# Extending the pairwise fast-multiply scheme of the down projection to an eighth k-pair in its second column pass

A Trainium2 kernel in Tile, reviewed for correctness before it was run.

## The reference

~~~python
import jax, jax.numpy as jnp
from jax import lax
import numpy as np
D_MODEL = 2048
BATCH = 1
SEQ = 256
DEPTH = 2
MIX_WIDTH = D_MODEL
RET_HEADS = 4
RET_QK_DIM = D_MODEL // 8
RET_V_DIM = D_MODEL // 8
RET_WIDTH = RET_HEADS * RET_V_DIM
RET_CHUNK = 256
MOBA_HEADS = 8
MOBA_HEAD_DIM = D_MODEL // 16
MOBA_WIDTH = MOBA_HEADS * MOBA_HEAD_DIM
MOBA_BLOCK = 256
MOBA_TOPK = 3
MOBA_QUERY_CHUNK = 16
D_FF = 11 * D_MODEL // 4
CONV_WIDTH = 3
NORM_EPS = 1e-6
NEG_INF = -1e30
IN_SIZES = (RET_HEADS * RET_QK_DIM, RET_HEADS * RET_QK_DIM, RET_WIDTH, RET_WIDTH,
            MOBA_WIDTH, MOBA_WIDTH, MOBA_WIDTH)
IN_COLS = sum(IN_SIZES)
IN_SPLITS = tuple(int(v) for v in np.cumsum(IN_SIZES)[:-1])
kernel_name = "hybrid_retention_moba_convffn"
def rms_norm(x, g):
    xf = x.astype(jnp.float32)
    y = xf * lax.rsqrt(jnp.mean(xf * xf, axis=-1, keepdims=True) + NORM_EPS)
    return (y * g.astype(jnp.float32)).astype(x.dtype)
def pad_to_multiple(a, axis, mult):
    pad = (-a.shape[axis]) % mult
    if pad == 0:
        return a
    widths = [(0, 0)] * a.ndim
    widths[axis] = (0, pad)
    return jnp.pad(a, widths)
def retention_log_decay():
    gamma = 1.0 - 2.0 ** (-5.0 - jnp.arange(RET_HEADS, dtype=jnp.float32))
    return jnp.log(gamma)
def chunkwise_retention(q, k, v):
    B, H, S, dk = q.shape
    dv = v.shape[-1]
    C = RET_CHUNK
    N = S // C
    dt = q.dtype
    log_g = retention_log_decay()
    i = jnp.arange(C, dtype=jnp.float32)
    diff = i[:, None] - i[None, :]
    inner_decay = jnp.where(diff >= 0, jnp.exp(log_g[:, None, None] * jnp.maximum(diff, 0.0)), 0.0)
    q_decay = jnp.exp(log_g[:, None] * (i + 1.0))
    k_decay = jnp.exp(log_g[:, None] * (C - 1.0 - i))
    chunk_decay = jnp.exp(log_g * C)
    qc = q.reshape(B, H, N, C, dk)
    kc = k.reshape(B, H, N, C, dk) * (dk ** -0.5)
    vc = v.reshape(B, H, N, C, dv)
    scores = jnp.einsum('bhncd,bhnsd->bhncs', qc, kc) * inner_decay[:, None].astype(dt)
    inner = jnp.einsum('bhncs,bhnse->bhnce', scores, vc)
    chunk_kv = jnp.einsum('bhnsd,bhnse->nbhde', kc * k_decay[:, None, :, None].astype(dt), vc)
    cdec = chunk_decay[:, None, None].astype(dt)
    def step(state, kv):
        return state * cdec + kv, state
    _, states = lax.scan(step, jnp.zeros((B, H, dk, dv), dt), chunk_kv)
    cross = jnp.einsum('bhncd,nbhde->bhnce', qc, states) * q_decay[:, None, :, None].astype(dt)
    return (inner + cross).reshape(B, H, S, dv)
def alibi_slopes(n):
    return 2.0 ** (-8.0 * (jnp.arange(n, dtype=jnp.float32) + 1.0) / n)
def moba_attention(q, k, v):
    B, H, S, dh = q.shape
    L = MOBA_BLOCK
    NB = S // L
    Qc = MOBA_QUERY_CHUNK
    NC = S // Qc
    top_k = min(MOBA_TOPK, NB)
    scale = dh ** -0.5
    kb = k.reshape(B, H, NB, L, dh)
    vb = v.reshape(B, H, NB, L, dh)
    k_mean = jnp.mean(kb.astype(jnp.float32), axis=3)
    gate = jnp.einsum('bhsd,bhnd->bhsn', q.astype(jnp.float32), k_mean)
    own_block = jnp.arange(S) // L
    fully_past = jnp.arange(NB)[None, :] < own_block[:, None]
    gate = jnp.where(fully_past, gate, -jnp.inf)
    _, sel = lax.top_k(gate, top_k)
    slopes = alibi_slopes(H)
    qs = jnp.moveaxis(q.reshape(B, H, NC, Qc, dh), 2, 0)
    sels = jnp.moveaxis(sel.reshape(B, H, NC, Qc, top_k), 2, 0)
    b_ix = jnp.arange(B)[:, None, None, None]
    h_ix = jnp.arange(H)[None, :, None, None]
    key_off = jnp.arange(L)
    def attend(args):
        c, q_c, sel_c = args
        t = c * Qc + jnp.arange(Qc)
        blk = (c * Qc) // L
        k_own = lax.dynamic_index_in_dim(kb, blk, axis=2, keepdims=False)
        v_own = lax.dynamic_index_in_dim(vb, blk, axis=2, keepdims=False)
        k_sel = kb[b_ix, h_ix, sel_c]
        v_sel = vb[b_ix, h_ix, sel_c]
        dist_own = (t[:, None] - (blk * L + key_off)[None, :]).astype(jnp.float32)
        dist_sel = (t[:, None, None] - (sel_c[..., None] * L + key_off)).astype(jnp.float32)
        logit_own = jnp.einsum('bhqd,bhld->bhql', q_c, k_own).astype(jnp.float32) * scale
        logit_sel = jnp.einsum('bhqd,bhqkld->bhqkl', q_c, k_sel).astype(jnp.float32) * scale
        logit_own = jnp.where(dist_own >= 0, logit_own - slopes[:, None, None] * dist_own, NEG_INF)
        valid = (sel_c < blk)[..., None]
        logit_sel = jnp.where(valid, logit_sel - slopes[:, None, None, None] * dist_sel, NEG_INF)
        logits = jnp.concatenate([logit_own, logit_sel.reshape(B, H, Qc, top_k * L)], axis=-1)
        p = jax.nn.softmax(logits, axis=-1).astype(v.dtype)
        out = (jnp.einsum('bhql,bhld->bhqd', p[..., :L], v_own)
               + jnp.einsum('bhqkl,bhqkld->bhqd', p[..., L:].reshape(B, H, Qc, top_k, L), v_sel))
        return out
    out = lax.map(attend, (jnp.arange(NC), qs, sels))
    return jnp.moveaxis(out, 0, 2).reshape(B, H, S, dh)
def to_heads(a, n_heads):
    B, S, _ = a.shape
    return a.reshape(B, S, n_heads, -1).transpose(0, 2, 1, 3)
def hybrid_mixer(h, w_in, ret_norm_g, q_norm_g, k_norm_g, w_out):
    B, S, _ = h.shape
    proj = h @ w_in
    rq, rk, rv, rg, mq, mk, mv = jnp.split(proj, IN_SPLITS, axis=-1)
    y_r = chunkwise_retention(pad_to_multiple(to_heads(rq, RET_HEADS), 2, RET_CHUNK),
                              pad_to_multiple(to_heads(rk, RET_HEADS), 2, RET_CHUNK),
                              pad_to_multiple(to_heads(rv, RET_HEADS), 2, RET_CHUNK))[:, :, :S]
    y_r = rms_norm(y_r.transpose(0, 2, 1, 3), ret_norm_g)
    y_r = y_r.reshape(B, S, RET_WIDTH) * jax.nn.silu(rg)
    qm = rms_norm(to_heads(mq, MOBA_HEADS), q_norm_g)
    km = rms_norm(to_heads(mk, MOBA_HEADS), k_norm_g)
    vm = to_heads(mv, MOBA_HEADS)
    y_m = moba_attention(pad_to_multiple(qm, 2, MOBA_BLOCK),
                         pad_to_multiple(km, 2, MOBA_BLOCK),
                         pad_to_multiple(vm, 2, MOBA_BLOCK))[:, :, :S]
    y_m = y_m.transpose(0, 2, 1, 3).reshape(B, S, MOBA_WIDTH)
    return jnp.concatenate([y_r, y_m], axis=-1) @ w_out
def conv_ffn(h, w_gate, w_up, conv_w, conv_b, w_down):
    S = h.shape[1]
    a = h @ w_gate
    a_pad = jnp.pad(a, ((0, 0), (CONV_WIDTH - 1, 0), (0, 0)))
    conv = conv_b
    for j in range(CONV_WIDTH):
        conv = conv + conv_w[j] * a_pad[:, j:j + S]
    return (jax.nn.silu(conv) * (h @ w_up)) @ w_down
def setup_inputs(seed: int = 0) -> dict:
    key = jax.random.key(seed)
    ks = jax.random.split(key, 13)
    nrm = jax.random.normal
    f32 = jnp.float32
    return {
        "x": nrm(ks[0], (BATCH, SEQ, D_MODEL), f32),
        "ln1_g": 1.0 + 0.02 * nrm(ks[1], (DEPTH, D_MODEL), f32),
        "w_in": nrm(ks[2], (DEPTH, D_MODEL, IN_COLS), f32) * D_MODEL ** -0.5,
        "ret_norm_g": 1.0 + 0.02 * nrm(ks[3], (DEPTH, RET_HEADS, RET_V_DIM), f32),
        "q_norm_g": 1.0 + 0.02 * nrm(ks[4], (DEPTH, MOBA_HEAD_DIM), f32),
        "k_norm_g": 1.0 + 0.02 * nrm(ks[5], (DEPTH, MOBA_HEAD_DIM), f32),
        "w_out": nrm(ks[6], (DEPTH, MIX_WIDTH, D_MODEL), f32) * MIX_WIDTH ** -0.5,
        "ln2_g": 1.0 + 0.02 * nrm(ks[7], (DEPTH, D_MODEL), f32),
        "w_gate": nrm(ks[8], (DEPTH, D_MODEL, D_FF), f32) * D_MODEL ** -0.5,
        "w_up": nrm(ks[9], (DEPTH, D_MODEL, D_FF), f32) * D_MODEL ** -0.5,
        "conv_w": nrm(ks[10], (DEPTH, CONV_WIDTH, D_FF), f32) * CONV_WIDTH ** -0.5,
        "conv_b": 0.02 * nrm(ks[11], (DEPTH, D_FF), f32),
        "w_down": nrm(ks[12], (DEPTH, D_FF, D_MODEL), f32) * D_FF ** -0.5,
    }
def reference(x, ln1_g, w_in, ret_norm_g, q_norm_g, k_norm_g, w_out, ln2_g, w_gate, w_up, conv_w, conv_b, w_down):
    for l in range(DEPTH):
        h = rms_norm(x, ln1_g[l])
        x = x + hybrid_mixer(h, w_in[l], ret_norm_g[l], q_norm_g[l], k_norm_g[l], w_out[l])
        h = rms_norm(x, ln2_g[l])
        x = x + conv_ffn(h, w_gate[l], w_up[l], conv_w[l], conv_b[l], w_down[l])
    return x
_drawn_inputs = setup_inputs
def setup_inputs(seed=0):
    import zlib
    import numpy as np
    out = dict(_drawn_inputs(seed))
    spreads = {}
    factors = {'ret_norm_g': 4.688, 'q_norm_g': 8.0, 'k_norm_g': 8.0, 'ln2_g': 2.71, 'conv_b': 3.916}
    for name, (base, spread) in spreads.items():
        noise = np.random.default_rng([zlib.crc32(name.encode()), seed]).standard_normal(out[name].shape)
        drawn = base * np.exp(spread * noise) if base else spread * noise
        out[name] = __import__('jax').numpy.asarray(drawn.astype(out[name].dtype))
    for name, factor in factors.items():
        out[name] = (out[name] * factor).astype(out[name].dtype)
    return out
~~~

## The kernel before

This version passed the check below.

~~~python
from contextlib import ExitStack
import numpy as np
import concourse.bass as bass
import concourse.tile as tile
from concourse import mybir
from concourse.masks import make_identity
from concourse._compat import with_exitstack
F32 = mybir.dt.float32
F32R = mybir.dt.float32r
AF = mybir.ActivationFunctionType
OP = mybir.AluOpType
AX = mybir.AxisListType
P = 128
S = 256
D = 2048
L = 2
KD = D // P
IN_COLS = 7168
RH, RDK = 4, 256
MH, MDH = 8, 128
FF = 5632
KF = FF // P
NC = 512
UK = 2
EPS = 1e-6
MASKED = -2.56e32
@with_exitstack
def trunk(ctx, tc, x, ln1_g, w_in, ret_norm_g, q_norm_g, k_norm_g, w_out, ln2_g,
          w_gate, w_up, conv_w, conv_b, w_down, decay, dneg, out):
    nc = tc.nc
    pe, act, dve, pool = nc.tensor, nc.scalar, nc.vector, nc.gpsimd
    xin = x[0].rearrange("(a p) d -> p a d", p=P)
    xout = out[0].rearrange("(a p) d -> p a d", p=P)
    const = ctx.enter_context(tc.tile_pool(name="const", bufs=1))
    wpool = ctx.enter_context(tc.tile_pool(name="wpool", bufs=3))
    tmp = ctx.enter_context(tc.tile_pool(name="tmp", bufs=2))
    psum = ctx.enter_context(tc.tile_pool(name="psum", bufs=8, space=bass.MemoryType.PSUM))
    ctx.enter_context(tc.manual_schedule())
    def bank():
        return psum.tile([P, 512], F32, tag="bank", name="bank")
    def f(ap):
        return ap.bitcast(F32)
    def split(hi, lo, src, scale=None):
        if scale is None:
            act.activation(hi, src, AF.Copy)
            dve.tensor_tensor(lo, src, f(hi), op=OP.subtract)
        else:
            act.activation(hi, src, AF.Copy, scale=scale)
            dve.scalar_tensor_tensor(lo, src, scale, f(hi), op0=OP.mult, op1=OP.subtract)
    def split_all(parts):
        for hi, lo, src, scale in parts:
            act.activation(hi, src, AF.Copy, scale=scale)
        for hi, lo, src, scale in parts:
            dve.scalar_tensor_tensor(lo, src, scale, f(hi), op0=OP.mult, op1=OP.subtract)
    def mm3(o, a_hi, a_lo, b_hi, b_lo, first, last, **kw):
        pe.matmul(o, a_hi, b_hi, start=first, stop=False, **kw)
        pe.matmul(o, a_hi, b_lo, start=False, stop=False, **kw)
        pe.matmul(o, a_lo, b_hi, start=False, stop=last, **kw)
    xs = const.tile([P, 2, D], F32, name="xs")
    ident = const.tile([P, P], F32, name="ident")
    make_identity(nc, ident)
    staging = tc.tile_pool(name="staging", bufs=1)
    stage = staging.__enter__().tile([P, 6, P], F32, name="stage")
    rows = [[] for _ in range(6)]
    def put(t, ap, q):
        n = ap.shape[0]
        at = sum(r for r in rows[t])
        q.dma_start(stage[at:at + n, t, :], ap)
        rows[t].append(n)
        return at
    g1_at = put(0, ln1_g.rearrange("l (k p) -> (l k) p", p=P), nc.scalar)
    nc.sync.dma_start(xs[:, :, 0:S], xin[:, :, 0:S])
    g2_at = put(5, ln2_g.rearrange("l (k p) -> (l k) p", p=P), nc.gpsimd)
    gr_at = put(5, ret_norm_g.rearrange("l h (k p) -> (l h k) p", p=P), nc.gpsimd)
    gq_at = put(5, q_norm_g, nc.gpsimd)
    gk_at = put(5, k_norm_g, nc.gpsimd)
    for l in range(L):
        put(1 + 2 * l, conv_w[l, 0:2].rearrange("c (k p) -> (c k) p", p=P), nc.gpsimd)
        put(2 + 2 * l, conv_w[l, 2].rearrange("(k p) -> k p", p=P), nc.gpsimd)
        put(2 + 2 * l, conv_b[l].rearrange("(k p) -> k p", p=P), nc.gpsimd)
    par = const.tile([P, 6, P], F32, name="par")
    dn = const.tile([P, 384], F32, name="dn")
    nc.gpsimd.dma_start(dn, dneg)
    mhalf = const.tile([P, 8], F32, name="mhalf")
    pool.memset(mhalf, -0.5)
    ssx = const.tile([P, 2, 4], F32, name="ssx")
    junk = const.tile([P, NC], mybir.dt.bfloat16, name="junk")
    def params(ts):
        for t in ts:
            n = sum(rows[t])
            pt = bank()
            pe.transpose(pt[:, :n], stage[:n, t, :], ident[:n, :n])
            dve.tensor_copy(par[:, t, :n], pt[:, :n])
    def pcol(t, at):
        return par[:, t, at:at + 1]
    units = []
    loads = []
    slots = {}
    pre = {}
    now = [0]
    def later(n, fn, *a):
        slots.setdefault(now[0] + n, []).append((fn, a))
    def at_unit(i, fn, *a):
        slots.setdefault(i, []).append((fn, a))
    def chunk(w, col, kts, lhs, mode, done):
        box = {}
        n = len(kts)
        step = 1 if mode == "wm2" else UK
        for u in range(0, n, step):
            loads.append((w, kts[u][0], col, mode))
            units.append((len(loads) - 1, (), lhs, [k for _, k in kts[u:u + step]], mode,
                          box, u == 0, u + step >= n, done))
    def quads(w, col, lhs, order, extra, box, combine, done):
        total = {}
        def adds(kind):
            return {"P": "abcd", "s1": "ac", "s0": "1", "s2": "57", "s3": "b6"}[kind]
        flat = []
        at = {}
        for it in order:
            if isinstance(it, int):
                loads.append((w, it, col, "wm2"))
                flat.append(("P", it, len(loads) - 1, ()))
                continue
            kind, k1, k2 = it
            if kind == "s1":
                loads.append((w, k2, col, "wm2"))
                loads.append((w, k1, col, "wm2"))
                at[k1] = len(loads) - 1
            flat.append((kind, (k1, k2), at[k1] - (1 if kind in ("s1", "s3") else 0),
                         (at[k1], at[k1] - 1) if kind == "s2" else ()))
        for i, (kind, *_) in enumerate(flat):
            for b in adds(kind):
                total.setdefault(b, []).append(i)
        last_s = max((i for i, x in enumerate(flat) if x[0] != "P"), default=-1)
        for i, (kind, k, ld, more) in enumerate(flat):
            ends = {b: (total[b][0] == i, total[b][-1] == i) for b in adds(kind)}
            units.append((ld, more, lhs, k, kind, box, ends, i == len(flat) - 1, done))
            if i == last_s:
                at_unit(len(units) - 1, combine, box)
    hT = {}
    yT = {}
    gT = {}
    def h_of(k):
        return hT[k // 4][:, k % 4]
    def y_of(k):
        return yT["t"][:, k]
    def g_of(k):
        return gT["t"][:, k]
    def finalize(c, l, which):
        add, last = fin_acc.pop("acc", None), l == L
        cs = slice(c * NC, (c + 1) * NC)
        if add is not None:
            for t in range(2):
                dve.tensor_tensor(xs[:, t, cs], add[t], xs[:, t, cs], op=OP.add)
                if last:
                    (nc.gpsimd if c < 2 else nc.sync).dma_start(xout[:, t, cs], xs[:, t, cs])
        if last:
            return
        for t in range(2):
            act.activation(junk, xs[:, t, cs], AF.Square, accum_out=ssx[:, t, c:c + 1])
    fin_acc = {}
    def transposed(c, l, which, halves=(0, 1), banks=None):
        if halves[0] == 0:
            hT[c] = const.tile([P, 4, 2, S], F32R, tag=f"h{c}", name=f"h{c}")
        cs = c * NC
        parts = []
        def at(k):
            i = l * KD + 4 * c + k
            return (0, g1_at + i) if which == 1 else (5, g2_at + i)
        for b in halves:
            pt = (banks[b] if banks else bank()).rearrange("p (k t) -> p k t", k=2)
            for kk in range(2):
                k = 2 * b + kk
                for t in range(2):
                    pe.transpose(pt[:, kk, t * P:(t + 1) * P], xs[:, t, cs + k * P:cs + (k + 1) * P], ident)
            parts += [(hT[c][:, 2 * b + kk, 0], hT[c][:, 2 * b + kk, 1], pt[:, kk], pcol(*at(2 * b + kk)))
                      for kk in range(2)]
        split_all(parts)
    row = {}
    def row_factor():
        ms = tmp.tile([P, 2], F32, tag="ms", name="ms")
        dve.tensor_reduce(ms, ssx, axis=AX.X, op=OP.add)
        dve.tensor_scalar(ms, ms, 1.0 / D, EPS, op0=OP.mult, op1=OP.add)
        r = const.tile([P, 2], F32, tag="rstd", name="rstd", bufs=2)
        pool.tensor_tensor(r, ms, mhalf[:, :2], op=OP.pow)
        row["r"] = r
    def row_square():
        r2 = const.tile([P, 2], F32, tag="r2", name="r2", bufs=2)
        dve.tensor_tensor(r2, row["r"], row["r"], op=OP.mult)
        row["r2"] = r2
    def row_bcast():
        pt = bank()
        for t in range(2):
            pe.transpose(pt[:, t * P:(t + 1) * P], row["r"][:, t:t + 1].to_broadcast([P, P]), ident)
        rb = const.tile([P, S], F32, tag="rb", name="rb")
        dve.tensor_copy(rb, pt[:, :S])
        row["rb"] = rb
    def norm_tail(l, which):
        row_factor()
        if which == 1:
            later(2, row_square)
        else:
            later(3, row_bcast)
    def x_done(cs, l, which):
        def fn(acc):
            for i, c in enumerate(cs):
                fin_acc["acc"] = acc[2 * i:2 * i + 2]
                finalize(c, l, which)
                if l < L:
                    if c > 1:
                        later(1 + i, transposed, c, l, which)
                    elif which == 2:
                        later(1 + i, transposed, c, l, which, (0, 1), acc[2 * i:2 * i + 2])
                    if c == 3:
                        norm_tail(l, which)
        return fn
    A = {}
    def open_attention():
        st = ExitStack()
        A["stack"] = st
        A["p"] = st.enter_context(tc.tile_pool(name="attn", bufs=1))
        A["w"] = st.enter_context(tc.tile_pool(name="attnw", bufs=1))
        yT["t"] = A["p"].tile([P, KD, 2, S], F32R, tag="yT", name="yT")
        A["dec"] = A["p"].tile([P, RH, 384], F32, tag="dec", name="dec")
        nc.gpsimd.dma_start(A["dec"], decay.rearrange("p (h c) -> p h c", h=RH))
    def close_attention():
        A.pop("stack").close()
    def moba_qk(l, hc, which):
        def fn(acc):
            raw = A["p"].tile([P, 2, 4, P], F32, tag="raw", name="raw")
            ss = A["w"].tile([P, 2, 4], F32, tag="ss", name="ss", bufs=2)
            for t in range(2):
                act.activation(raw[:, t], acc[t].rearrange("p (h d) -> p h d", h=4), AF.Copy)
                sq = A["p"].tile([P, 4, P], F32, tag="sq", name="sq")
                pool.tensor_tensor(sq, raw[:, t], raw[:, t], op=OP.mult)
                dve.tensor_reduce(ss[:, t], sq, axis=AX.X, op=OP.add)
            def factor():
                r, r2 = row["r"], row["r2"]
                for t in range(2):
                    dve.tensor_scalar(ss[:, t], ss[:, t], r2[:, t:t + 1], 1.0 / MDH, op0=OP.mult, op1=OP.mult)
                dve.tensor_scalar(ss, ss, EPS, None, op0=OP.add)
                fac = A["w"].tile([P, 2, 4], F32, tag=f"fac{which}", name="fac")
                pool.tensor_tensor(fac.rearrange("p a b -> p (a b)"), ss.rearrange("p a b -> p (a b)"),
                                   mhalf, op=OP.pow)
                A[which, "fac"] = fac
            def scale():
                r = row["r"]
                fac = A[which, "fac"]
                for t in range(2):
                    if which == "q":
                        dve.tensor_scalar(fac[:, t], fac[:, t], r[:, t:t + 1], MDH ** -0.5, op0=OP.mult, op1=OP.mult)
                    else:
                        dve.tensor_scalar(fac[:, t], fac[:, t], r[:, t:t + 1], None, op0=OP.mult)
                        dve.tensor_tensor(raw[:, t], raw[:, t],
                                          fac[:, t, :, None].to_broadcast([P, 4, P]), op=OP.mult)
            def turn():
                T = A["p"].tile([P, 4, 2, S], F32R, tag=f"{which}T", name=f"{which}T")
                A[which, "T"] = T
                g = pcol(5, (gq_at if which == "q" else gk_at) + l)
                for b in range(2):
                    pt = bank().rearrange("p (k t) -> p k t", k=2)
                    for hh in range(2):
                        for t in range(2):
                            pe.transpose(pt[:, hh, t * P:(t + 1) * P], raw[:, t, 2 * b + hh], ident)
                    split(T[:, 2 * b:2 * b + 2, 0], T[:, 2 * b:2 * b + 2, 1], pt, g)
            later(1, factor)
            later(2, scale)
            later(3 if which == "q" else 5, turn)
        return fn
    def v_done(key):
        def fn(acc):
            v = A["p"].tile([P, 2, 2, NC], F32R, tag=key, name=key)
            A[key] = v
            for t in range(2):
                split(v[:, t, 0], v[:, t, 1], acc[t], row["r"][:, t:t + 1])
        return fn
    def moba_head(h):
        hh = h % 4
        q, k, v = A["q", "T"], A["k", "T"], A["mv"]
        fac = A["q", "fac"]
        st = {}
        def scores():
            sc = bank()
            for t in range(2):
                ts, ks = slice(t * P, (t + 1) * P), slice(0, (t + 1) * P)
                mm3(sc[:, t * P:t * P + (t + 1) * P], q[:, hh, 0, ts], q[:, hh, 1, ts],
                    k[:, hh, 0, ks], k[:, hh, 1, ks], True, True)
            bias = A["w"].tile([P, 384], F32, tag="bias", name="bias")
            pool.tensor_scalar(bias, dn, 2.0 ** -(h + 1), 0.0, op0=OP.mult, op1=OP.add)
            lg = A["w"].tile([P, 384], F32, tag="lg", name="lg")
            pr = A["w"].tile([P, 384], F32, tag="pr", name="pr")
            nm = A["w"].tile([P, 2], F32, tag="nm", name="nm", bufs=2)
            sm = A["w"].tile([P, 2], F32, tag="sm", name="sm", bufs=2)
            cols = (slice(0, P), slice(P, 384))
            for t, c in enumerate(cols):
                dve.scalar_tensor_tensor(lg[:, c], sc[:, c], fac[:, t, hh:hh + 1], bias[:, c],
                                         op0=OP.mult, op1=OP.add)
                dve.tensor_reduce(nm[:, t:t + 1], lg[:, c], axis=AX.X, op=OP.max, negate=True)
                act.activation(pr[:, c], lg[:, c], AF.Exp, bias=nm[:, t:t + 1], accum_out=sm[:, t:t + 1])
            st.update(pr=pr, sm=sm, cols=cols)
        def probs():
            pr, sm = st["pr"], st["sm"]
            inv = A["w"].tile([P, 2], F32, tag="inv", name="inv", bufs=2)
            dve.reciprocal(inv, sm)
            for t, c in enumerate(st["cols"]):
                dve.tensor_scalar(pr[:, c], pr[:, c], inv[:, t:t + 1], None, op0=OP.mult)
        def turn():
            pt = bank()
            for b in range(3):
                src = (0, P, 2 * P)[b]
                pe.transpose(pt[:, b * P:(b + 1) * P], st["pr"][:, src:src + P], ident)
            T = A["w"].tile([P, 2, 384], F32R, tag="pT", name="pT")
            split(T[:, 0], T[:, 1], pt[:, :384])
            st["T"] = T
        def values():
            T = st["T"]
            o = bank()
            vs = slice(hh * P, (hh + 1) * P)
            mm3(o[:, 0:S], v[:, 0, 0, vs], v[:, 0, 1, vs], T[:, 0, 0:S], T[:, 1, 0:S], True, False)
            mm3(o[:, P:S], v[:, 1, 0, vs], v[:, 1, 1, vs], T[:, 0, S:384], T[:, 1, S:384], False, True)
            y = yT["t"]
            split(y[:, 8 + h, 0], y[:, 8 + h, 1], o[:, :S])
        scores()
        later(1, probs)
        later(3, turn)
        later(5, values)
    def ret_qk(key):
        def fn(acc):
            T = A["p"].tile([P, 4, 2, S], F32R, tag=key, name=key)
            A[key] = T
            u = A["p"].tile([P, 2, 4, P], F32, tag="raw", name="uq").rearrange("p a h d -> p (a h d)").rearrange(
                "p (k t) -> p k t", k=4)
            for k in range(4):
                act.activation(u[:, k], acc[k][:, S:], AF.Copy)
            for k in range(4):
                dve.tensor_tensor(u[:, k], acc[k][:, :S], u[:, k], op=OP.add)
            def parts():
                for b in range(2):
                    split(T[:, 2 * b:2 * b + 2, 0], T[:, 2 * b:2 * b + 2, 1], u[:, 2 * b:2 * b + 2])
            later(1, parts)
        return fn
    def gate_done(acc):
        G = A["p"].tile([P, 2, NC], F32, tag="rg", name="rg")
        A["rg"] = G
        for t in range(2):
            act.activation(G[:, t], acc[t], AF.Silu, scale=row["r"][:, t:t + 1])
    R = {}
    def ret_scores(h):
        hh = h % 2
        q, k = A["rq"], A["rk"]
        sc = bank()
        for b, (sl, tl, o) in enumerate(((slice(0, P), slice(0, S), slice(0, S)),
                                         (slice(P, S), slice(P, S), slice(S, 384)))):
            for kt in range(2):
                i = 2 * hh + kt
                mm3(sc[:, o], k[:, i, 0, sl], k[:, i, 1, sl], q[:, i, 0, tl], q[:, i, 1, tl], kt == 0, kt == 1)
        s = A["w"].tile([P, 384], F32, tag="rs", name="rs")
        T = A["w"].tile([P, 2, 384], F32R, tag="rT", name="rT")
        for b, o in enumerate((slice(0, S), slice(S, 384))):
            dve.scalar_tensor_tensor(s[:, o], sc[:, o], row["r"][:, b:b + 1], A["dec"][:, h, o],
                                     op0=OP.mult, op1=OP.mult)
        split(T[:, 0], T[:, 1], s)
        R[h, "T"] = T
    def ret_values(h):
        hh = h % 2
        T, v = R[h, "T"], A["rv"]
        vs = slice(hh * S, (hh + 1) * S)
        y = bank().rearrange("p (t e) -> p t e", t=2)
        mm3(y[:, 0], T[:, 0, 0:P], T[:, 1, 0:P], v[:, 0, 0, vs], v[:, 0, 1, vs], True, True)
        mm3(y[:, 1], T[:, 0, P:S], T[:, 1, P:S], v[:, 0, 0, vs], v[:, 0, 1, vs], True, False)
        mm3(y[:, 1], T[:, 0, S:384], T[:, 1, S:384], v[:, 1, 0, vs], v[:, 1, 1, vs], False, True)
        ss = A["w"].tile([P, 2], F32, tag="rss", name="rss", bufs=2)
        for t in range(2):
            act.activation(junk[:, :S], y[:, t], AF.Square, accum_out=ss[:, t:t + 1])
        dve.tensor_tensor(ss, ss, row["r2"], op=OP.mult)
        dve.tensor_scalar(ss, ss, 1.0 / RDK, EPS, op0=OP.mult, op1=OP.add)
        fac = A["w"].tile([P, 2], F32, tag="rfac", name="rfac", bufs=2)
        pool.tensor_tensor(fac, ss, mhalf[:, :2], op=OP.pow)
        pool.tensor_tensor(fac, fac, row["r"], op=OP.mult)
        R[h, "y"], R[h, "fac"] = y, fac
    def ret_gate(h):
        hh = h % 2
        y, fac, G = R[h, "y"], R[h, "fac"], A["rg"]
        z = A["w"].tile([P, 2, S], F32, tag="z", name="z")
        for t in range(2):
            dve.scalar_tensor_tensor(z[:, t], y[:, t], fac[:, t:t + 1], G[:, t, hh * S:(hh + 1) * S],
                                     op0=OP.mult, op1=OP.mult)
        R[h, "z"] = z
    def ret_turn(l, h):
        z = R[h, "z"]
        pt = bank()
        if h > 1:
            R["spare", l].append(pt)
        pt = pt.rearrange("p (k t) -> p k t", k=2)
        y = yT["t"]
        for kk in range(2):
            for t in range(2):
                pe.transpose(pt[:, kk, t * P:(t + 1) * P], z[:, t, kk * P:(kk + 1) * P], ident)
        split_all([(y[:, 2 * h + kk, 0], y[:, 2 * h + kk, 1], pt[:, kk], pcol(5, gr_at + 8 * l + 2 * h + kk))
                   for kk in range(2)])
    FFN = {}
    def open_ffn():
        st = ExitStack()
        FFN["stack"] = st
        FFN["p"] = st.enter_context(tc.tile_pool(name="ffn", bufs=1))
        st = ExitStack()
        FFN["wstack"] = st
        FFN["w"] = st.enter_context(tc.tile_pool(name="ffnw", bufs=2))
        gT["t"] = FFN["p"].tile([P, KF, 2, S], F32R, tag="gT", name="gT")
    def close_ffn():
        FFN.pop("dstack").close()
        FFN.pop("stack").close()
    E, TA = {}, {}
    def open_down(end):
        FFN.pop("wstack").close()
        st = ExitStack()
        FFN["dstack"] = st
        p = st.enter_context(tc.tile_pool(name="down", bufs=1))
        TA["t"] = p.tile([P, 2, 4, P], F32, tag="tA", name="tA")
        for i in range(2):
            rfree.append((p.tile([P, 2, NC], F32, tag=f"rawx{i}", name="wraw"), end))
        wfree.append((p.tile([P, UK, NC], F32R, tag="hix", name="whi"),
                      p.tile([P, UK, NC], F32R, tag="lox", name="wlo"), end))
    def open_out(end):
        TA["t"] = A["p"].tile([P, 2, 4, P], F32, tag="raw", name="tA")
        A["end"] = end
    def spare_out():
        flat = {}
        for key in ("rq", "kT"):
            flat[key] = A["p"].tile([P, 4, 2, S], F32R, tag=key, name=key).rearrange("p a b c -> p (a b c)")
        halves = [x[:, i * 1024:(i + 1) * 1024].rearrange("p (k n) -> p k n", k=2)
                  for x in flat.values() for i in range(2)]
        wfree.append((halves[0], halves[1], A["end"]))
        for x in halves[2:]:
            rfree.append((f(x), A["end"]))
    def left_side(k, tag, src, steps=(0, 1, 2, 3), nq=2):
        tA = TA["t"][:, :nq]
        a11, a21, a12, a22 = (tA[:, :, i] for i in range(4))
        flat = tA.rearrange("p q a c -> p q (a c)")
        e = []
        def first():
            dve.tensor_tensor(tA.rearrange("p q (k t) c -> p (q k) (t c)", k=2), f(src[:, k:k + 2 * nq, 0]),
                              f(src[:, k:k + 2 * nq, 1]), op=OP.add)
        def second():
            dve.tensor_tensor(a22, a21, a22, op=OP.subtract)
            dve.tensor_tensor(a21, a11, a21, op=OP.subtract)
        def third():
            dve.tensor_tensor(a11, a22, a11, op=OP.subtract)
            dve.tensor_tensor(a12, a12, a11, op=OP.add)
        def high():
            e.append(const.tile([P, 4, 2, S], F32R, tag=tag, name="e").rearrange(
                "p (q s) c t -> p q s (c t)", q=2)[:, :nq])
            act.activation(e[0][:, :, 0], flat, AF.Copy)
        def low():
            dve.tensor_tensor(e[0][:, :, 1], flat, f(e[0][:, :, 0]), op=OP.subtract)
            for q in range(nq):
                E[k + 2 * q] = e[0][:, q].rearrange("p s (a c) -> p s a c", a=4)
        first()
        for n, g in zip(steps, (second, third, high, low)):
            later(1 + n, g)
    def combine_of(pair, bs):
        lo_, hi_ = (slice(c * NC, (c + 1) * NC) for c in pair)
        def add(t, cs, x, op=OP.add):
            dve.tensor_tensor(xs[:, t, cs], xs[:, t, cs], x, op=op)
        def fn(box):
            p1, p5, p6, p7 = (box["acc"][b] for b in "1567")
            v, w = (TA["t"][:, i].rearrange("p a c -> p (a c)") for i in range(2))
            act.activation(v, p1, AF.Copy)
            def one():
                add(0, hi_, p1)
                dve.tensor_tensor(v, p6, v, op=OP.add)
                add(0, lo_, p5)
            def two():
                dve.tensor_tensor(w, p7, v, op=OP.add)
                add(1, lo_, p5)
                add(0, lo_, v, OP.subtract)
            def three():
                add(1, hi_, w)
                add(1, lo_, w, OP.subtract)
                for g in bs:
                    g()
            later(1, one)
            later(2, two)
            later(3, three)
        return fn
    def ffn_gate(l, c):
        def fn(acc):
            w = FFN["w"]
            sr = w.tile([P, 4, S], F32, tag="sr", name="sr")
            FFN["sr"] = sr
            def tile_of(i):
                ft = 4 * c + i
                u = w.tile([P, S], F32, tag="u", name="u", bufs=3)
                a = w.tile([P, S + 2], F32, tag="a", name="a", bufs=4)
                cv = w.tile([P, S], F32, tag="cv", name="cv", bufs=4)
                act.activation(u, acc[i][:, S:], AF.Copy)
                pool.memset(a[:, 0:2], 0.0)
                def joined():
                    dve.tensor_tensor(u, acc[i][:, :S], u, op=OP.add)
                    dve.tensor_tensor(a[:, 2:], u, row["rb"], op=OP.mult)
                def tap0():
                    act.activation(cv, a[:, 0:S], AF.Identity, scale=pcol(1 + 2 * l, ft), bias=pcol(2 + 2 * l, KF + ft))
                def taps():
                    dve.scalar_tensor_tensor(cv, a[:, 1:S + 1], pcol(1 + 2 * l, KF + ft), cv, op0=OP.mult, op1=OP.add)
                    dve.scalar_tensor_tensor(cv, a[:, 2:], pcol(2 + 2 * l, ft), cv, op0=OP.mult, op1=OP.add)
                def silu():
                    act.activation(cv, cv, AF.Silu)
                    pool.tensor_tensor(sr[:, i], cv, row["rb"], op=OP.mult)
                later(1, joined)
                later(2, tap0)
                later(3, taps)
                later(4, silu)
            tile_of(0)
            for i in range(1, 4):
                later(i, tile_of, i)
        return fn
    def ffn_up(l, c):
        def fn(acc):
            w = FFN["w"]
            sr = FFN["sr"]
            def tile_of(i):
                ft = 4 * c + i
                g = gT["t"][:, ft]
                u = w.tile([P, S], F32, tag="u2", name="u2", bufs=4)
                act.activation(u, acc[i][:, S:], AF.Copy)
                def joined():
                    dve.tensor_tensor(u, acc[i][:, :S], u, op=OP.add)
                    dve.tensor_tensor(u, u, sr[:, i], op=OP.mult)
                def high():
                    act.activation(g[:, 0], u, AF.Copy)
                def low():
                    dve.tensor_tensor(g[:, 1], u, f(g[:, 0]), op=OP.subtract)
                later(1, joined)
                later(2, high)
                later(3, low)
            tile_of(0)
            for i in range(1, 4):
                later(i, tile_of, i)
        return fn
    LEFT1 = ((0, 6, 2), (1, 11, 2), (2, 28, 2), (3, 68, 1))
    def down_orders():
        def order(pairs, rest, first, gaps):
            rest = list(rest)
            o = [rest.pop(0) for _ in range(first)]
            for k, g in zip(pairs, gaps):
                q = (k, k + 1)
                seq = [("s1", *q), None, ("s0", *q), ("s2", *q), None, ("s3", *q)] + [None] * (g - 2)
                o += [rest.pop(0) if x is None else x for x in seq]
            return o + rest
        a = order(range(0, 12, 2), range(12, KF), 11, (3, 3, 3, 3, 3, 2))
        b = order(range(0, 14, 2), range(14, KF), 5, (3, 3, 3, 3, 3, 3, 3))
        return a, b
    kd = [(k, k) for k in range(KD)]
    for l in range(L):
        b = len(units)
        pre[b] = pre.get(b, []) + [open_attention]
        W = w_in[l]
        U = KD // UK
        RQ, RK, RV, RG, MQ, MK, MV = (i * 1024 for i in range(7))
        for hc in range(2):
            o = hc * NC
            chunk(W, MQ + o, kd, h_of, "wm", moba_qk(l, hc, "q"))
            chunk(W, MK + o, kd, h_of, "wm", moba_qk(l, hc, "k"))
            chunk(W, MV + o, kd, h_of, "wm", v_done("mv"))
            chunk(W, RK + o, kd, h_of, "ws4", ret_qk("rk"))
            chunk(W, RQ + o, kd, h_of, "ws4", ret_qk("rq"))
            chunk(W, RV + o, kd, h_of, "wm", v_done("rv"))
            chunk(W, RG + o, kd, h_of, "wm", gate_done)
            for i in range(4):
                at_unit(b + (3 + 7 * hc) * U + 2 + 6 * i, moba_head, 4 * hc + i)
            e = b + (6 + 7 * hc) * U
            for i in range(2):
                h = 2 * hc + i
                at_unit(e + 1 + 3 * i, ret_scores, h)
                at_unit(e + 3 + 3 * i, ret_values, h)
                at_unit(e + 8 + 2 * i, ret_gate, h)
                at_unit(e + 9 + 2 * i, ret_turn, l, h)
        b = len(units)
        o = [12, 13, 14, ("s1", 8, 9), 0, ("s0", 8, 9), ("s2", 8, 9), 1, ("s3", 8, 9), 2,
             ("s1", 10, 11), 3, ("s0", 10, 11), ("s2", 10, 11), 15, ("s3", 10, 11), 4, 5, 6, 7]
        at_unit(b - 5, open_out, b + 2 * len(o))
        pre[b] = pre.get(b, []) + [spare_out]
        at_unit(b - 4, lambda: left_side(8, "h3", yT["t"], (1, 2, 3, 4)))
        R["spare", l] = []
        box1, box2 = {"spare": R["spare", l]}, {}
        box2["from"] = box1
        for c, box in ((0, box1), (2, box2)):
            quads(w_out[l], c * NC, y_of, o, E, box, combine_of((c, c + 1), ()), x_done((c, c + 1), l, 2))
        b = len(units)
        pre[b] = pre.get(b, []) + [close_attention, open_ffn]
        for c in range(FF // NC):
            chunk(w_gate[l], c * NC, kd, h_of, "ws4", ffn_gate(l, c))
            chunk(w_up[l], c * NC, kd, h_of, "ws4", ffn_up(l, c))
        kf = [(k, k) for k in range(KF)]
        b = len(units)
        order1, order2 = down_orders()
        end = b + len(order1) + len(order2)
        pre[b + 6] = [lambda end=end: open_down(end)]
        def left(j, nq):
            left_side(4 * j, f"h{j}", gT["t"], (0, 1, 2, 3), nq)
        for j, i, nq in LEFT1:
            at_unit(b + i, left, j, nq)
        box1, box2 = {}, {}
        box2["from"] = box1
        quads(w_down[l], 0, g_of, order1, E, box1, combine_of((0, 1), ()), x_done((0, 1), l + 1, 1))
        def next_x(l=l):
            if l + 1 < L:
                later(1, transposed, 0, l + 1, 1)
                later(2, transposed, 1, l + 1, 1)
        quads(w_down[l], 2 * NC, g_of, order2, E, box2, combine_of((2, 3), (next_x,)), x_done((2, 3), l + 1, 1))
        b = len(units)
        pre[b] = pre.get(b, []) + [close_ffn]
    raws, parts = {}, {}
    rfree = [(wpool.tile([P, UK, NC], F32, tag=f"raw{i}", name="wraw", bufs=1), 1 << 30) for i in range(4)]
    wfree = [(wpool.tile([P, UK, NC], F32R, tag=f"whi{i}", name="whi", bufs=1),
              wpool.tile([P, UK, NC], F32R, tag=f"wlo{i}", name="wlo", bufs=1), 1 << 30) for i in range(3)]
    user, final = {}, {}
    for i, u in enumerate(units):
        for ld in (u[0], *u[1]):
            user.setdefault(ld, i)
            final[ld] = i
    def take(free, i):
        for at, x in enumerate(free):
            if i < x[-1]:
                return free.pop(at)
    def load(i):
        w, k, col, mode = loads[i]
        got = take(rfree, final[i])
        if got is None:
            return False
        raws[i] = got
        if mode == "wm2":
            nc.sync.dma_start(got[0], w[k * P:(k + 1) * P, col:col + 2 * NC].rearrange("p (c n) -> p c n", c=2))
        else:
            nc.sync.dma_start(got[0], w[k * P:(k + UK) * P, col:col + NC].rearrange("(k p) n -> p k n", p=P))
        return True
    def prepare(i):
        ld, more, mode = units[i][0], units[i][1], units[i][4]
        got = take(wfree, i)
        if got is None:
            return False
        hi, lo = got[:2]
        raw = raws[ld][0]
        if mode == "s2":
            r1, r2 = (raws[x][0] for x in more)
            dve.tensor_tensor(r1[:, 1], r1[:, 1], r1[:, 0], op=OP.add)
            dve.tensor_tensor(r1[:, 0], r2[:, 0], r1[:, 0], op=OP.add)
            dve.tensor_tensor(r2[:, 0], r1[:, 1], r2[:, 0], op=OP.add)
            dve.tensor_tensor(r2[:, 1], r2[:, 0], r2[:, 1], op=OP.add)
        if mode == "s0":
            split(hi[:, 0], lo[:, 0], raw[:, 1])
        else:
            split(hi, lo, raw)
        for x in {ld, *more}:
            if final[x] == i:
                rfree.append(raws.pop(x))
        parts[i] = got
        return True
    def seven(i):
        _, _, lhs, k, kind, box, ends, last, done = units[i]
        hi, lo = parts[i][:2]
        acc = box.setdefault("acc", {})
        other = box.get("from")
        for b, like in zip("abcd1567", "1567abcd"):
            if b in ends and ends[b][0]:
                acc[b] = other["acc"][like] if other else box["spare"].pop(0) if b in "15" and "spare" in box else bank()
        if kind == "P":
            a = lhs(k)
            for b, c, t in (("c", 0, 0), ("d", 0, 1), ("a", 1, 0), ("b", 1, 1)):
                ts = slice(t * P, (t + 1) * P)
                mm3(acc[b], a[:, 0, ts], a[:, 1, ts], hi[:, c], lo[:, c], *ends[b])
        else:
            k1, k2 = lhs(k[0]), lhs(k[1])
            s2, s3, s4, s1 = (E[k[0]][:, :, x] for x in range(4))
            for b, c, a in {"s1": (("c", 0, s4), ("a", 1, k2[:, :, 0:P])),
                            "s0": (("1", 0, k1[:, :, 0:P]),),
                            "s2": (("7", 0, s3), ("5", 1, s1)),
                            "s3": (("6", 0, s2), ("b", 1, k2[:, :, P:]))}[kind]:
                mm3(acc[b], a[:, 0], a[:, 1], hi[:, c], lo[:, c], *ends[b])
        wfree.append(parts.pop(i))
        if last:
            done([acc[b] for b in "cdab"])
    def multiply(i):
        if units[i][4][0] in "Ps":
            seven(i)
            return
        _, _, lhs, keys, mode, box, first, last, done = units[i]
        hi, lo = parts[i][:2]
        wfree.append(parts.pop(i))
        if first:
            box["acc"] = [bank() for _ in range(4 if mode in ("ws4", "wm2") else 2)]
        acc = box["acc"]
        if mode == "wm2":
            a = lhs(keys[0])
            for c in range(2):
                for t in range(2):
                    ts = slice(t * P, (t + 1) * P)
                    mm3(acc[2 * c + t], a[:, 0, ts], a[:, 1, ts], hi[:, c], lo[:, c], first, last)
            if last:
                done(acc)
            return
        if mode == "wm":
            for t in range(2):
                ts = slice(t * P, (t + 1) * P)
                for j, key in enumerate(keys):
                    a = lhs(key)
                    mm3(acc[t], a[:, 0, ts], a[:, 1, ts], hi[:, j], lo[:, j], first and j == 0, last and j == UK - 1)
            if last:
                done(acc)
            return
        for j, key in enumerate(keys):
            a = lhs(key)
            st, sp = first and j == 0, last and j == UK - 1
            for c in range(4):
                cs = slice(c * P, (c + 1) * P)
                if mode == "ws4":
                    pe.matmul(acc[c], hi[:, j, cs], a, start=st, stop=False)
                    pe.matmul(acc[c][:, :S], lo[:, j, cs], a[:, 0], start=False, stop=sp)
                else:
                    o = acc[c // 2][:, (c % 2) * S:(c % 2 + 1) * S]
                    pe.matmul(o, hi[:, j, cs], a[:, 0], start=st and c % 2 == 0, stop=False, skip_group_check=True)
                    pe.matmul(o, hi[:, j, cs], a[:, 1], start=False, stop=False, skip_group_check=True)
                    pe.matmul(o, lo[:, j, cs], a[:, 0], start=False, stop=sp, skip_group_check=True)
        if last:
            done(acc)
    n = len(units)
    loaded = 0
    def load_to(i):
        nonlocal loaded
        while loaded < min(len(loads), i) and load(loaded):
            loaded += 1
    load_to(1)
    nc.sync.dma_start(xs[:, :, S:NC], xin[:, :, S:NC])
    for c, k in ((1, 2), (2, 3), (3, 4)):
        load_to(k)
        nc.sync.dma_start(xs[:, :, c * NC:(c + 1) * NC], xin[:, :, c * NC:(c + 1) * NC])
    warm = bank()
    def spin(m):
        for _ in range(m):
            pe.transpose(warm[:, :P], ident, ident)
    spin(9)
    params([0])
    spin(2)
    transposed(0, 0, 1, (0,))
    spin(4)
    prepare(0)
    transposed(0, 0, 1, (1,))
    spin(4)
    prepared = 1
    at_unit(0, transposed, 1, 0, 1)
    at_unit(0, finalize, 0, 0, 1)
    at_unit(1, transposed, 2, 0, 1)
    at_unit(1, finalize, 1, 0, 1)
    at_unit(2, finalize, 2, 0, 1)
    at_unit(3, transposed, 3, 0, 1)
    at_unit(3, finalize, 3, 0, 1)
    at_unit(4, norm_tail, 0, 1)
    at_unit(5, params, range(1, 6))
    at_unit(5, staging.__exit__, None, None, None)
    pre[6] = [open_attention]
    del pre[0]
    for i in range(n):
        now[0] = i
        for fn in pre.get(i, []):
            fn()
        load_to(len(loads))
        while prepared < n and max((units[prepared][0], *units[prepared][1])) < loaded and prepare(prepared):
            prepared += 1
            load_to(len(loads))
        multiply(i)
        for fn, a in slots.pop(i, []):
            fn(*a)
    for fn in pre.get(n, []):
        fn()
    assert not slots, sorted(slots)
def _decay():
    gamma = np.float32(1.0) - np.float32(2.0) ** (np.float32(-5.0) - np.arange(RH, dtype=np.float32))
    log_g = np.log(gamma.astype(np.float32)).astype(np.float32)
    s = np.arange(P, dtype=np.float32)[:, None]
    diff = np.concatenate([np.arange(S, dtype=np.float32)[None] - s,
                           np.arange(P, S, dtype=np.float32)[None] - (s + P)], axis=1)
    d = np.exp(log_g[None, :, None] * np.maximum(diff, 0)[:, None, :]).astype(np.float32)
    d = np.where(diff[:, None, :] >= 0, d, np.float32(0)) * np.float32(RDK ** -0.5)
    return d.reshape(P, RH * 384).astype(np.float32)
def _dneg():
    t = np.arange(P, dtype=np.float32)[:, None]
    dist = np.concatenate([t - np.arange(P, dtype=np.float32)[None],
                           t + P - np.arange(S, dtype=np.float32)[None]], axis=1)
    return np.where(dist >= 0, -dist, np.float32(MASKED)).astype(np.float32)
_INS = ["x", "ln1_g", "w_in", "ret_norm_g", "q_norm_g", "k_norm_g", "w_out", "ln2_g",
        "w_gate", "w_up", "conv_w", "conv_b", "w_down"]
_OUTS = [((1, S, D), "float32")]
def kernel(**inputs):
    import concourse.bacc as _bacc
    from concourse.bass_utils import run_bass_kernel_spmd as _run
    nc = _bacc.Bacc("TRN2", target_bir_lowering=False, num_devices=1)
    arrays, args = {}, []
    given = {name: np.ascontiguousarray(inputs[name]) for name in _INS}
    given["decay"] = _decay()
    given["dneg"] = _dneg()
    for name, a in given.items():
        arrays[f"in_{name}_dram"] = a
        args.append(nc.dram_tensor(f"in_{name}_dram", a.shape, mybir.dt.from_np(a.dtype), kind="ExternalInput").ap())
    for i, (shape, dtype) in enumerate(_OUTS):
        args.append(nc.dram_tensor(f"out_{i}_dram", shape, mybir.dt.from_np(np.dtype(dtype)), kind="ExternalOutput").ap())
    with tile.TileContext(nc) as tc:
        trunk(tc, *args)
    r = _run(nc, [arrays], core_ids=[0])
    return r.results[0]["out_0_dram"]
~~~

## The change

The down projection multiplies pairs of k-tiles with a seven-product (Strassen–Winograd) scheme, and its second pass covers seven such pairs. The change builds the left-hand combinations for `E[14]` as well as `E[12]`, using the idle half of the `h3` tile, and runs pair (14, 15) through the scheme too, which removes one block product. The gaps of the later pairs shrink from 3 to 2 so that the remaining plain k-tiles still interleave with the pair units.

~~~diff
--- before.py
+++ after.py
@@ -536,9 +536,9 @@
             tile_of(0)
             for i in range(1, 4):
                 later(i, tile_of, i)
         return fn
-    LEFT1 = ((0, 6, 2), (1, 11, 2), (2, 28, 2), (3, 68, 1))
+    LEFT1 = ((0, 6, 2), (1, 11, 2), (2, 28, 2), (3, 68, 2))
     def down_orders():
         def order(pairs, rest, first, gaps):
             rest = list(rest)
             o = [rest.pop(0) for _ in range(first)]
@@ -547,9 +547,9 @@
                 seq = [("s1", *q), None, ("s0", *q), ("s2", *q), None, ("s3", *q)] + [None] * (g - 2)
                 o += [rest.pop(0) if x is None else x for x in seq]
             return o + rest
         a = order(range(0, 12, 2), range(12, KF), 11, (3, 3, 3, 3, 3, 2))
-        b = order(range(0, 14, 2), range(14, KF), 5, (3, 3, 3, 3, 3, 3, 3))
+        b = order(range(0, 16, 2), range(16, KF), 5, (3, 3, 3, 3, 2, 2, 2, 2))
         return a, b
     kd = [(k, k) for k in range(KD)]
     for l in range(L):
         b = len(units)
~~~

## The check

The check is the build for the chip, then a run in the instruction-level simulator with its race detector on. The run must end, and the outputs must be finite and agree with the reference within bounds. The ways it can end:

A. it passes
B. a data race: two accesses to the same memory (SBUF, PSUM or DRAM) that nothing orders, a PSUM bank conflict among them
C. a semaphore race: a wait that different increments can meet, or an increment or clear that is not ordered with a wait and can change what the wait sees
D. deadlock or hang: instructions wait on each other for ever, whether the build finds the cycle, the simulator stops, or the run times out
E. NaN or inf turns up in an output or on the way
F. wrong values: finite, but they differ from the reference by more than the check allows
G. a read of memory that was never written or still holds another tile's data, or an access out of bounds
H. the build refuses the kernel: no space, an operand or instruction that the hardware rules do not allow, or a check of the builder such as low-precision accumulation
I. the chip stops the program with an error

## The review, before the run

**Unit counts in the second pass.** `order` emits four pair units plus `g` plain units per pair.
- Old `b`: 30 plain tiles, 5 first, 21 in gaps. The last pair's gap of 3 puts one plain unit after its `s3` and 4 are left over, so 5 plain units follow the last `s3`.
- New `b`: `range(16, KF)` has 28 tiles, 5 first, 3·4+2·4 = 20 in gaps, 3 left over. The last gap is 2, so nothing in `seq` follows `s3`. Only 3 plain units follow it.
- With the down phase starting at b, order1 fills b+0..55. Order2's pairs start at 61, 68, 75, 82, 89, 95, 101 and 107. The last `s3` is b+112, the last unit b+115, and the next layer begins at b+116.

**What hangs on that tail.** `combine` runs in the slot of the last `s3` and schedules `later(1, one)`, `later(2, two)`, `later(3, three)`. `three` therefore runs in slot b+115. The main loop calls `multiply(i)` before `slots.pop(i, [])`, and `seven` calls `done` inside `multiply`.
- `x_done`, hence `finalize`, now runs before `three`. In the last layer `dma_start(xout…)` is issued before `add(1, hi_, w)` and `add(1, lo_, w, OP.subtract)`, so rows 128–255 of columns 1024–2047 would leave without `w`. In layer 0 `ssx` is squared from the incomplete row tile. Either alone gives wrong values.
- `three` also calls `next_x`, which does `later(1, transposed, 0, …)` and `later(2, transposed, 1, …)`. These land in slots b+116 and b+117, after the multiplies of the next layer's units 0 and 1. Before the change they landed on b+115 and b+116 of a 58-unit pass whose last index was b+113+… counted the same way: last `s3` + 4 and + 5, both still inside the pass.

**The read this produces.** Layer 1's unit 0 multiplies `h_of(0)` and `h_of(1)`, that is `hT[0]`. The dictionary still holds layer 0's FFN tile, tag `h0`, `bufs=1`. `left_side(0, "h0", …)` has meanwhile taken that tag for `E[0]`/`E[2]`, first written in `high`.

The old tile's release depends on all its accessors, and one is now a layer-1 matmul. The `E` write on ScalarE needs the slot that this release frees. The `s1` matmuls need `E`, and the layer-1 matmul sits behind them in the PE stream under `manual_schedule`. That is a cycle: `E` write → release → layer-1 matmul → `s1` matmul → `E` write. It should be found at build, before any numerics matter. Unit 2 is safe by itself: it reads `hT[1]`, replaced in slot b+117.

**Checked and found safe.**
- Order1: last `s3` at b+51, four plain units after it, `three` at b+54, `done` at b+55.
- The `w_out` order also ends with four plain units (`4, 5, 6, 7`).
- `E[14]`: `left(3, nq=2)` starts at b+68 and finishes by about b+72; the first use of pair 12 is b+101. `src[:, 12:16]` is within `gT`, and shapes match the other `nq=2` calls.
- `TA`: order1's combine ends by b+54, left(3) uses it at 68–72, order2's combine at 112 onward.
- Tag `h3`: `hT[3]` was last read by the gate and up projections.
- Accumulator banks: `box2["from"]` reuse is unchanged; first and last flags come from `total`.
- Raw weight slots: six buffers, at most two held per pair. `end` is recomputed from the lengths.
- Final `assert not slots`: the last layer's `three` is in the last slot, and `next_x` adds nothing there.
- Numerics of one more pair are of the same kind as the existing seven.

**Least trusted place:** the three-unit tail after the last `s3`, against the `later(3, three)` and `next_x` delays. If the builder did not tie the old tile's release to the late reader, the outcome would be a stale-tile read, or else wrong values.

A 3%, B 2%, C 1%, D 66%, E 1%, F 12%, G 11%, H 3%, I 1%.

Forecast: D

## The result

The version deadlocked.

~~~text
DeadlockException: Deadlock detected!
Tile e_7876 (needed by I-7877, InstActivation from kernel.py::453) is waiting for a slot of tag 'h0' of pool 'const' (bufs=1); all of that tag's slots are held by h0_3130.
If the tiles on a line above must be live at the same time, raise bufs= for their tag or give some of them another tag.
  line 806, in kernel: with tile.TileContext(nc) as tc:
~~~

## The repair

A later version passed the same check. Against the failing version:

~~~diff
--- before.py
+++ after.py
@@ -548,7 +548,7 @@
                 o += [rest.pop(0) if x is None else x for x in seq]
             return o + rest
         a = order(range(0, 12, 2), range(12, KF), 11, (3, 3, 3, 3, 3, 2))
-        b = order(range(0, 16, 2), range(16, KF), 5, (3, 3, 3, 3, 2, 2, 2, 2))
+        b = order(range(0, 16, 2), range(16, KF), 5, (3, 3, 3, 2, 2, 2, 2, 2))
         return a, b
     kd = [(k, k) for k in range(KD)]
     for l in range(L):
~~~

## Why

**The fault.** The line `b = order(range(0, 16, 2), range(16, KF), 5, (3, 3, 3, 3, 2, 2, 2, 2))` leaves too few plain units after the last `s3`. The code assumes a longer tail and does not check it.

`combine` runs in the slot of the last `s3`, and `later(3, three)` puts the final adds three slots later. `next_x`, called from `three`, puts `transposed(0, …)` one slot after that. `done` runs inside `multiply` of the pass's last unit, before that unit's slot is popped. With T plain units after the last `s3`, `three` precedes `done` only if T ≥ 4. `transposed(0, …)` lands inside the pass under the same condition.

Let the down phase of layer 0 start at unit b. Order1 takes b+0 to b+55.
- Before: 30 plain tiles, 5 + 21 placed. The last `s3` is b+108 and T = 5. `next_x` fills slots b+112 and b+113, and b+113 is the last unit.
- Failing: 28 plain tiles, 5 + 20 placed. The last `s3` is b+112, T = 3, and the last unit is b+115. `three` runs in slot b+115, and `transposed(0, …)` in slot b+116, after `multiply(b+116)`.

Unit b+116 is layer 1's first unit. It reads `h_of(0)` and `h_of(1)` while `hT[0]` still names layer 0's FFN input tile.

**How the message arises.** In code order the holder comes first. The FFN input tile, tag `h0`, is written by `transposed(0, 0, 2)` before the gate and up projections. The waiter comes next: `left(0, …)` at b+6 puts `high` in slot b+9, and its `act.activation(e[0][:, :, 0], flat, AF.Copy)` is the first write of `e`, also tag `h0`, one slot. The holder's last reader, the matmul of unit b+116, comes after both.

So `e` waits for the holder's release, and the release waits for that late matmul. The matmul follows the `s1` matmuls of b+11 on TensorE, which read `E[0]`. Its weight split also follows `high` on ScalarE. This can only occur in layer 0, because no unit follows the last layer's down projection to read `hT[0]`. Of the loop, the message names only the waiter, with its tag and instruction, and the holder. Which edge the builder used to close the loop is inferred from code order.

**The repair.** Changing the fourth gap from 3 to 2 moves one plain unit to the tail: 5 + 19 placed, 4 left over. The pass is still 60 units. The last `s3` becomes b+111, `three` runs in slot b+114, and `transposed(0, …)` in slot b+115, before unit b+116. `transposed(1, …)` in slot b+116 still precedes unit b+118, the first to read `hT[1]`. The old `h0` tile then has no reader after the FFN, and the loop is gone.

It is a cure. It also puts `three` ahead of `done` at b+115, so `finalize` sums squares and stores `xout` from complete rows. The run shows the repaired version passing.

The tool's advice to raise `bufs=` would not have been enough (not run). Unit b+116 would still multiply the wrong input, and `finalize` would still precede `three`.

The `LEFT1` change to `(3, 68, 2)` has nothing to do with the fault. It stays in the version that passed, and so does the eighth pair. No run shows what values the failing order would have given.

## On a chip

The build stops, so nothing reaches the chip. By the code, the wait loop is real under the order in which each engine gets its instructions, and the Trainium skill's "Debugging Trainium Hangs" lists unsatisfiable dependencies as a cause of hangs. With the loop merely avoided, the late `three` and the stale `hT[0]` would still give wrong numbers on a chip (not run).

## The review in hindsight

The review forecast D and named the loop that the tool reported, with the right tag, holder and waiter. The deciding step was to count the plain units after the last `s3`, then set `later(3, three)` and `next_x` against the fact that `multiply(i)` runs before `slots.pop(i, [])`. That gave slots b+116 and b+117 and the late reader of `hT[0]`.

One passage is flawed. The review says that before the change the transposes "landed on b+115 and b+116 of a 58-unit pass whose last index was b+113+…". The old last `s3` was b+108, so they landed on b+112 and b+113, and b+113 was the last index. The rule it states next, "last `s3` + 4 and + 5, both still inside the pass", is correct.

It closed the loop through TensorE only. The split of layer 1's first weights on ScalarE, queued after `high`, gives a second path that it did not mention.

## What to carry to other kernels

When work is scheduled by relative delays such as `later(n, …)`, a change to an order list must be checked against the number of units left after the last trigger. Work that slips past the end of a phase can let the next phase read a dictionary entry that still names the old tile. That late read extends the old tile's life, and with `bufs=1` it can close a loop with a later tile of the same tag. When the builder suggests more buffers, first check whether the late reader was meant to read that tile at all.
